# A change to a kernel

A Trainium2 kernel in raw Bass. Each change is traced through the code before it is run; then its result is given, and at the end why.

## The inputs

From the reference program:

~~~python
D_MODEL = 2048
BATCH = 1
SEQ = 256
DEPTH = 1
HEAD_DIM = 64
N_MIX_HEADS = D_MODEL // HEAD_DIM
A_HEADS = 3 * N_MIX_HEADS // 8
B_GROUPS = N_MIX_HEADS // 4
C_HEADS = N_MIX_HEADS - A_HEADS - B_GROUPS
A_WIDTH = A_HEADS * HEAD_DIM
B_WIDTH = B_GROUPS * HEAD_DIM
C_WIDTH = C_HEADS * HEAD_DIM
D_MIX = A_WIDTH + B_WIDTH + C_WIDTH
DILATED_PATTERNS = ((128, 1), (512, 4), (2048, 16))
BLOCK = 128
REL_BUCKETS = 32
REL_MAX_DISTANCE = 2048
CHUNK = 128
W_LORA = 64
A_LORA = 64
G_LORA = 256
C_LORA = W_LORA + A_LORA + G_LORA
C_IN_COLS = 3 * C_WIDTH + C_LORA
RWKV_GN_EPS = 64e-5
MEM_TOKENS = 256
MEM_HEADS = 4
MEM_HEAD_DIM = 128
MEM_INNER = MEM_HEADS * MEM_HEAD_DIM
D_FF = 5632
CONV_WIDTH = 3
IN_COLS = 3 * A_WIDTH + 2 * B_WIDTH + C_IN_COLS
NORM_EPS = 1e-6
NEG_INF = -1e30
DEPTH_2 = 2
HEAD_DIM_2 = 128
WINDOW = 128
RMS_EPS = 1e-6
NEG_INF_2 = -1e30
SWA_HEADS = 8
SWA_KV_HEADS = 2
SWA_WIDTH = SWA_HEADS * HEAD_DIM_2
SWA_KV_WIDTH = SWA_KV_HEADS * HEAD_DIM_2
def setup_inputs(seed=0):
    out = dict(first_inputs(seed))
    for name, value in second_inputs(seed + 1).items():
        if name != "x":
            out[name + "_2"] = value
    return out
def setup_inputs(seed=0):
    import zlib
    import numpy as np
    out = dict(_drawn_inputs(seed))
    spreads = {}
    factors = {'rwkv_a0': 3.366,
     'rwkv_k_k': 8.0,
     'rwkv_ln_bias': 8.0,
     'ffn_conv_b': 7.701,
     'norm_g_2': 8.0,
     'swa_sink_2': 8.0,
     'mla_q_norm_2': 8.0,
     'mla_w_uq_2': 3.237,
     'mla_kv_norm_2': 8.0,
     'diff_lambda_2': 2.766,
     'diff_subln_2': 8.0,
     'final_norm_2': 2.865}
    for name, (base, spread) in spreads.items():
        noise = np.random.default_rng([zlib.crc32(name.encode()), seed]).standard_normal(out[name].shape)
        drawn = base * np.exp(spread * noise) if base else spread * noise
        out[name] = jnp.asarray(drawn.astype(out[name].dtype))
    for name, factor in factors.items():
        out[name] = (out[name] * factor).astype(out[name].dtype)
    return out
~~~

## The kernel

This version passes the check below. Parts that the changes do not touch are left out, as marked.

~~~python
from contextlib import ExitStack
import math
import numpy as np
import concourse.bass as bass
from concourse import mybir
F32 = mybir.dt.float32
F32R = mybir.dt.float32r
I32 = mybir.dt.int32
ALU = mybir.AluOpType
ACT = mybir.ActivationFunctionType
AX = mybir.AxisListType
P = 128
S = 256
TB = S // P
D = 2048
KB = D // P
HD = 64
A_H, B_G, C_H = 12, 8, 12
A_W, B_W, C_W = A_H * HD, B_G * HD, C_H * HD
CB = C_W // P
M_H, M_D = 4, 128
M_I = M_H * M_D
D_FF = 5632
FB = D_FF // P
REL = 32
EPS, GN_EPS = 1e-6, 64e-5
NEG = -1e30
BIG = 1e30
LAYERS = 2
Z_COLS = 3 * A_W + 2 * B_W + 3 * C_W + 384
W2_COLS = 5824
L2_HALF = 32
PARAM_BLOCKS = [("g_mix", 16), ("g_mem", 16), ("g_ffn", 16), ("g_src", 16), ("g_l0", 16), ("g_l1", 16),
# ... lines 34 to 39 left out
N_PARAM = _n
class Program:
    ENGINES = ("pe", "act", "dve", "pool", "sp")
    def __init__(self, nc, ctx):
        self.queue = {e: [] for e in self.ENGINES}
        self.done = {e: ctx.enter_context(nc.semaphore(f"done_{e}")) for e in self.ENGINES}
        self.count = dict.fromkeys(self.ENGINES, 0)
        self.dma_sems = {}
        self.nc, self.ctx = nc, ctx
    def wait(self, engine, *after):
        for token in flat(after):
            self.queue[engine].append(lambda e, i, t=token: e.wait_ge(t[0], t[1]))
    def do(self, engine, fn, *after):
        self.wait(engine, *after)
        self.count[engine] += 1
        self.queue[engine].append(lambda e, i: fn(e).then_inc(self.done[engine], 1))
        return (self.done[engine], self.count[engine])
    def quiet(self, engine, fn, *after):
        self.wait(engine, *after)
        self.queue[engine].append(lambda e, i: fn(e))
    def dma(self, engine, out, in_, name, *after):
        if name not in self.dma_sems:
            self.dma_sems[name] = [self.ctx.enter_context(self.nc.semaphore(name)), 0]
        entry = self.dma_sems[name]
        entry[1] += 16
        self.wait(engine, *after)
        self.queue[engine].append(lambda e, i: e.dma_start(out, in_).then_inc(entry[0], 16))
        return (entry[0], entry[1])
    def all_done(self):
        return [(self.done[e], self.count[e]) for e in self.ENGINES if self.count[e]]
    def loop(self, n, bodies):
        for engine, body in bodies.items():
            def run(e, _i, body=body):
                with e.Fori(0, n) as i:
                    body(e, i)
            self.queue[engine].append(run)
    def once(self, i, bodies):
        for engine, body in bodies.items():
            self.queue[engine].append(lambda e, _i, body=body: body(e, i))
def flat(x):
    for t in x:
        if t is None:
            continue
        if isinstance(t, tuple) and len(t) == 2 and isinstance(t[1], int):
            yield t
        else:
            yield from flat(t)
def hybrid_two_blocks(nc, I, out):
    with ExitStack() as ctx:
        def sb(name, shape, dt=F32):
            return ctx.enter_context(nc.sbuf_tensor(name, shape, dt))
        prog = Program(nc, ctx)
        do, quiet, dma, wait = prog.do, prog.quiet, prog.dma, prog.wait
# ... lines 93 to 101 left out
        ARENA = 22400
        arena = sb("arena", [P, ARENA])
# ... lines 104 to 107 left out
        PS = ctx.enter_context(nc.psum_tensor("PS", [P, 8, 512], F32))
        def view(t, at, dims):
            n = int(np.prod(dims))
            v = t[:, at:at + n]
            if len(dims) == 1:
                return v
            names = "abcd"[:len(dims)]
            return v.rearrange(f"p ({' '.join(names)}) -> p {' '.join(names)}",
                               **{c: d for c, d in zip(names[1:], dims[1:])})
        def sp_(at, *dims):
            return view(spare, at, dims)
        def ar(at, *dims):
            return view(arena, at, dims)
        def sd(at, *dims):
            return view(side, at, dims)
        def par(name, k=0):
            return params[:, PARAM_AT[name] + k:PARAM_AT[name] + k + 1]
        def bcast(name, at, n):
            return bass.AP(I[name].tensor, at, [[0, P], [1, n]])
        small_at = [0]
        def col(n):
            a = small_at[0]
            small_at[0] += n
            assert small_at[0] <= 512
            return small[:, a:a + n]
        sem = {n: ctx.enter_context(nc.semaphore(n)) for n in
# ... lines 134 to 136 left out
        right_landed = [ctx.enter_context(nc.semaphore(f"right_landed{j}")) for j in range(4)]
        LO_CREDIT, UNIT_CREDIT, EVAC_CREDIT = 4, 2, 2
        state = {"unit": 0, "group": 0, "left": None}
        def load_unit(e, U, slot, dst_dims, src):
            e.wait_ge(sem["lo_made"], U + 1)
            dst = raw[:, slot, :dst_dims[0] * dst_dims[1]].rearrange("p (k n) -> p k n", k=dst_dims[0])
            if isinstance(src, tuple):
                half = dst_dims[1] // 2
                e.dma_start(dst[:, :, half:], src[1]).then_inc(right_landed[slot], 16)
                dst, src = dst[:, :, :half], src[0]
            e.dma_start(dst, src).then_inc(landed[slot], 16)
        def split_hi(e, U, quad, slot, n):
            e.wait_ge(landed[slot], quad * 16 + 16)
            e.wait_ge(sem["unit_used"], U + 1)
            e.activation(w_hi[:, slot % 2, :n], raw[:, slot, :n], ACT.Copy).then_inc(sem["hi_made"], 1)
        def split_lo(e, U, slot, n):
            e.wait_ge(sem["hi_made"], U + 1)
            e.tensor_tensor(w_lo[:, slot % 2, :n], raw[:, slot, :n],
                            w_hi[:, slot % 2, :n].bitcast(F32), ALU.subtract).then_inc(sem["lo_made"], 1)
        def three_pass(e, ps, l_hi, l_lo, r_hi, r_lo, start, stop, skip=False):
            e.matmul(ps, l_hi, r_hi, start=start, stop=False, skip_group_check=skip)
            e.matmul(ps, l_hi, r_lo, start=False, stop=False, skip_group_check=skip)
            return e.matmul(ps, l_lo, r_hi, start=False, stop=stop, skip_group_check=skip)
        def products(name, src, n_groups, evac_act, evac_dve, tok_cols=None, ch_cols=None, n_cols=512,
                     units=4, kb_per_unit=4, after=(), rolled=True, evac_after=(), finish=None, halves=False, more=False,
                     taken_before=False, fill=None):
            U0, G0 = state["unit"], state["group"]
            state["unit"] += units * n_groups
# ... lines 165 to 170 left out
            def group(g, parity, U, quad, first_slot):
                bank = [2 * parity, 2 * parity + 1]
                def sp(e):
                    for j in range(units):
                        load_unit(e, U + j, (first_slot + j) % 4, (kb_per_unit, n_cols), src(g, j))
                def act(e, j):
                    if halves:
                        e.wait_ge(right_landed[j], g * 16 + 16)
                    split_hi(e, U + j, quad, (first_slot + j) % 4, n)
                def dve(e, j):
                    split_lo(e, U + j, (first_slot + j) % 4, n)
# ... lines 182 to 215 left out
                def evac(e, which):
                    e.wait_ge(sem["unit_used"], UNIT_CREDIT + U + units)
                    fn, b = (evac_act, 0) if which == "act" else (evac_dve, 1)
                    fn(e, g, parity if finish else PS[:, bank[b], :]).then_inc(sem[which + "_evac"], 1)
                def end(e, which):
                    if finish:
                        finish[which](e, g, parity)
                return {"sp": sp, "act": act, "dve": dve, "pe": pe, "evac": evac, "end": end}
            def at(g):
                U = U0 + units * g
                return group(g, (G0 + g) % 2, U, U // 4, U % 4)
            def splitter(which):
                def one(e, g, grp, prev):
                    for j in range(units):
                        grp[which](e, j)
                        if j == min(1, units - 1) and prev is not None:
                            prev["evac"](e, which)
                    if prev is not None:
                        prev["end"](e, which)
                return one
            if fill:
                assert not rolled and units > 1
                for g in range(n_groups):
                    grp, prev = at(g), at(g - 1) if g else before
                    prog.once(0, {"sp": lambda e, i, q=grp: q["sp"](e)})
                    for j in range(units):
                        prog.once(0, {"pe": lambda e, i, q=grp, j=j: q["pe"](e, (j,)),
                                      "act": lambda e, i, q=grp, j=j: q["act"](e, j),
                                      "dve": lambda e, i, q=grp, j=j: q["dve"](e, j)})
                        if j == 1 and prev is not None:
                            prog.once(0, {w: lambda e, i, w=w, q=prev: q["evac"](e, w) for w in ("act", "dve")})
                            assert not finish
                        next(fill, None)
                last_group = at(n_groups - 1)
            elif units == 1:
                for g in range(n_groups):
                    grp, prev = at(g), at(g - 1) if g else before
                    prog.once(0, {"sp": lambda e, i, q=grp: q["sp"](e), "pe": lambda e, i, q=grp: q["pe"](e),
                                  "act": lambda e, i, g=g, q=grp, p=prev: splitter("act")(e, g, q, p),
                                  "dve": lambda e, i, g=g, q=grp, p=prev: splitter("dve")(e, g, q, p)})
                last_group = at(n_groups - 1)
            else:
                for which in ("act", "dve"):
                    prog.once(0, {which: lambda e, i, w=which: splitter(w)(e, 0, at(0), before)})
                prog.once(0, {"sp": lambda e, i: at(0)["sp"](e), "pe": lambda e, i: at(0)["pe"](e)})
                pairs = (n_groups - 1) // 2 if rolled else 0
                if pairs < 2:
                    pairs = 0
                def body(engine):
                    def run(e, i):
                        for k in range(2):
                            g = i * 2 + (1 + k)
                            U = i * (2 * units) + (U0 + units * (1 + k))
                            quad = i * 2 + (U0 // 4 + 1 + k)
                            grp = group(g, (G0 + 1 + k) % 2, U, quad, U0 % 4)
                            if engine in ("act", "dve"):
                                Up = i * (2 * units) + (U0 + units * k)
                                gp = i * 2 + k
                                prev = group(gp, (G0 + k) % 2, Up, quad, U0 % 4)
                                splitter(engine)(e, g, grp, prev)
                            else:
                                grp[engine](e)
                    return run
                if pairs:
                    prog.loop(pairs, {en: body(en) for en in ("sp", "pe", "act", "dve")})
                for g in range(1 + 2 * pairs, n_groups):
                    grp, prev = at(g), at(g - 1)
                    prog.once(0, {"sp": lambda e, i, q=grp: q["sp"](e), "pe": lambda e, i, q=grp: q["pe"](e),
                                  "act": lambda e, i, g=g, q=grp, p=prev: splitter("act")(e, g, q, p),
                                  "dve": lambda e, i, g=g, q=grp, p=prev: splitter("dve")(e, g, q, p)})
                last_group = at(n_groups - 1)
            if more:
                state["left"] = last_group
            else:
                prog.once(0, {w: lambda e, i, w=w, q=last_group: (q["evac"](e, w), q["end"](e, w))
                              for w in ("act", "dve")})
            G1, U1 = (G0, U0) if taken_before else (state["group"], state["unit"])
            return [(sem["act_evac"], EVAC_CREDIT + G1), (sem["dve_evac"], EVAC_CREDIT + G1),
                    (sem["unit_used"], UNIT_CREDIT + U1)]
        def w_cols(w, col0, stride=512, n_cols=512):
            v = w.rearrange("(k p) n -> p k n", p=P)
            return lambda g, j: v[:, 4 * j:4 * j + 4, bass.ds(g * stride + col0, n_cols)]
        def evac_pair(dst_a, dst_b):
            def act(e, g, bank):
                d = dst_a(g)
                return e.activation(d, bank[:, :_n(d)], ACT.Copy)
            def dve(e, g, bank):
                d = dst_b(g)
                return e.tensor_copy(d, bank[:, :_n(d)])
            return act, dve
        def _n(ap):
            return int(np.prod(ap.shape[1:]))
        def to_tokens(dst, col0):
            return evac_pair(lambda g: dst[:, 0, bass.ds(g * 512 + col0, 512)],
                             lambda g: dst[:, 1, bass.ds(g * 512 + col0, 512)])
        def to_channels(at, blk0):
            return evac_pair(lambda g: arena[:, bass.ds(g * 1024 + (at + blk0 * S), 512)],
                             lambda g: arena[:, bass.ds(g * 1024 + (at + blk0 * S + 512), 512)])
        rs = {"n": 0}
        work_bank_free = {b: [] for b in (4, 5, 6, 7)}
        bank_turn = [0]
        def next_bank():
            b = 4 + bank_turn[0] % 4
            bank_turn[0] += 1
            return b
        def fence_banks():
            f = prog.all_done()
            for b in work_bank_free:
                work_bank_free[b] = list(f)
            return f
        lanes = [dict(bank=2 * n, tbank=2 * n + 1, s=sp_(1024 * n, 512), p=sp_(1024 * n + 512, 512),
                      stat=(col(2), col(2), col(2)), free=[]) for n in range(4)]
        def run_lanes(jobs, on=lanes):
            jobs = list(jobs)
            running = [(lane, None) for lane in on]
            while running:
                nxt = []
                for lane, job in running:
                    if job is None:
                        if not jobs:
                            continue
                        job = jobs.pop(0)(lane)
                    nxt.append((lane, None if next(job, "end") == "end" else job))
                running = nxt
        def rstd_of(ssq, out_col, width, eps, n, after):
            t = do("dve", lambda e: e.tensor_scalar(out_col, ssq, 1.0 / width, eps, ALU.mult, ALU.add), after)
            t = do("dve", lambda e: e.reciprocal(out_col, out_col), t)
            return do("act", lambda e: e.activation(out_col, out_col, ACT.Sqrt), t)
        def sum_squares(src, junk, after, psum=False):
            ssq = col(2)
            if psum:
                return ssq, [do("act", lambda e, t=t: e.activation(junk(t), src(t), ACT.Square,
                                                                   accum_out=ssq[:, t:t + 1]), after)
                             for t in range(TB)]
            a = do("act", lambda e: e.activation(junk(0), src(0), ACT.Square, accum_out=ssq[:, 0:1]), after)
            b = do("dve", lambda e: e.scalar_tensor_tensor(out=junk(1), in0=src(1), scalar=1.0, in1=src(1),
                                                           op0=ALU.mult, op1=ALU.mult,
                                                           accum_out=ssq[:, 1:2]), after)
            return ssq, [a, b]
        def to_h(src, gain, after, n_blocks=KB, dst=None):
            hi, lo = dst or (h_hi, h_lo)
            made = []
            for n in range((n_blocks + 1) // 2):
                b = next_bank()
                ks = [k for k in (2 * n, 2 * n + 1) if k < n_blocks]
                wait("pe", *after, *work_bank_free[b])
                for k in ks:
                    for t in range(TB):
                        fn = (lambda e, k=k, t=t, b=b: e.transpose(
                            PS[:, b, ((k % 2) * 2 + t) * P:((k % 2) * 2 + t + 1) * P],
                            src[:, t, k * P:(k + 1) * P], ident[:, :]))
                        tok = do("pe", fn) if (k, t) == (ks[-1], TB - 1) else quiet("pe", fn)
                free = []
                if gain is None:
                    m = len(ks) * S
                    dh = hi[:, ks[0]:ks[-1] + 1, :].rearrange("p k n -> p (k n)")
                    dl = lo[:, ks[0]:ks[-1] + 1, :].rearrange("p k n -> p (k n)")
                    a = do("act", lambda e, b=b, dh=dh, m=m: e.activation(dh, PS[:, b, :m], ACT.Copy), tok, after)
                    v = do("dve", lambda e, b=b, dh=dh, dl=dl, m=m: e.tensor_tensor(
                        dl, PS[:, b, :m], dh.bitcast(F32), ALU.subtract), a)
                    free, made = [a, v], made + [a, v]
                else:
                    half = {k: PS[:, b, (k % 2) * S:(k % 2 + 1) * S] for k in ks}
                    for k in ks:
                        a = do("act", lambda e, k=k, p=half[k]: e.activation(hi[:, k, :], p, ACT.Copy,
                                                                             scale=gain(k)), tok, after)
                    for k in ks:
                        v = do("dve", lambda e, k=k, p=half[k]: e.scalar_tensor_tensor(
                            out=lo[:, k, :], in0=p, scalar=gain(k), in1=hi[:, k, :].bitcast(F32),
                            op0=ALU.mult, op1=ALU.subtract), a)
                    free, made = [a, v], made + [a, v]
                work_bank_free[b] = free
            return [made[-1], made[-2]]
        def norm_to_h(src, scaled, gain, after):
            ssq, t = sum_squares(lambda t: src[:, t, :], lambda t: scaled[:, t, :], after)
            rstd = col(2)
            t = rstd_of(ssq, rstd, D, EPS, 2, t)
            out_t = []
            for tb in range(TB):
                out_t.append(do("dve", lambda e, tb=tb: e.tensor_scalar(
                    scaled[:, tb, :], src[:, tb, :], rstd[:, tb:tb + 1], None, ALU.mult), t))
            return to_h(scaled, gain, [out_t, after])
        def add_normed(y, g_bcast, junk, after, psum=False):
            ssq, t = sum_squares(y, junk, after, psum)
            rstd = col(2)
            t = rstd_of(ssq, rstd, D, EPS, 2, t)
            last = []
            for tb in range(TB):
                a = do("dve", lambda e, tb=tb: e.scalar_tensor_tensor(
                    out=junk(tb), in0=y(tb), scalar=rstd[:, tb:tb + 1], in1=g_bcast, op0=ALU.mult,
                    op1=ALU.mult), t)
                last.append(do("dve", lambda e, tb=tb: e.tensor_tensor(
                    x[:, tb, :], x[:, tb, :], junk(tb), ALU.add), a))
            return last
        Z_QK, Z_V, Z_B, Z_C = 0, 3072, 4608, 6656
        CAT = 12032
        K_MEM, V_MEM = 16128, 17152
        HANKEL = 18176
        GAINS = 20352
        cat = ar(CAT, TB, D)
        gains = ar(GAINS, D)
        t_mem = dma("act", ar(0, TB, D), I["mem"][0].rearrange("(t p) d -> p t d", p=P), "mem_in")
        wait("sp", t_mem)
        dma("act", params[:, :], I["params"], "consts")
        dma("act", ident[:, :], I["ident"], "consts")
        t_const = dma("act", exch[:, :], I["exch"], "consts")
        for engine, name, n in (("sp", "lo_made", LO_CREDIT), ("pe", "unit_used", UNIT_CREDIT),
                                ("act", "act_evac", EVAC_CREDIT), ("dve", "dve_evac", EVAC_CREDIT)):
            prog.queue[engine].append(lambda e, i, s=sem[name], n=n: e.sem_inc(s, n))
        TBL, ONEHOT, WROW = 21248, 21264, 21648
        t_one = do("dve", lambda e: e.memset(arena[32:33, TBL:TBL + A_H], 1.0))
        dma("act", arena[0:REL, TBL:TBL + A_H], I["rel_bias_table"], "rel_in")
        t_rel = dma("act", arena[0:REL + 1, ONEHOT:ONEHOT + 384], I["onehot"], "rel_in")
        t_h = norm_to_h(ar(0, TB, D), cat, lambda k: par("g_src", k), [t_mem, t_const])
        kv = w_cols(I["mem_wkv"][0], 0)
        products("mem_k", kv, 1, *to_channels(K_MEM, 0), ch_cols=(0, 512), after=t_h, more=True)
        b = next_bank()
        t = do("pe", lambda e, b=b: e.matmul(PS[0:A_H, b, 0:384], arena[0:REL + 1, TBL:TBL + A_H],
                                        arena[0:REL + 1, ONEHOT:ONEHOT + 384], start=True, stop=True),
               t_one, t_rel, work_bank_free[b])
        t = do("dve", lambda e, b=b: e.tensor_copy(arena[0:A_H, WROW:WROW + 384], PS[0:A_H, b, 0:384]), t)
        work_bank_free[b] = [t]
        scratch = I["scratch"]
        t = dma("act", scratch, arena[0:A_H, WROW:WROW + 384], "rel_out", t)
        hankel = ar(HANKEL, A_H, S)
        t_hankel = dma("act", hankel, bass.AP(scratch.tensor, 0, [[1, P], [384, A_H], [1, S]]), "rel_back", t)
        t_x = dma("sp", x[:, :, :], I["x"][0].rearrange("(t p) d -> p t d", p=P), "x_in")
        kv2 = w_cols(I["mem_wkv"][0], M_I)
        v_mem = ar(V_MEM, TB, M_I)
        t_used = products("mem_v", kv2, 1, *to_tokens(v_mem, 0), tok_cols=(0, 512))
        t_h = norm_to_h(x, cat, lambda k: par("g_mix", k), [t_x, t_used])
        w_in = I["w_in"][0]
        z_v, z_b = ar(Z_V, TB, A_W), ar(Z_B, TB, 2 * B_W)
        def vb(t):
            def f(e, g, bank):
                if t == 0:
                    e.activation(z_v[:, t, 512:768], bank[:, 0:256], ACT.Copy)
                    return e.activation(z_b[:, t, 0:256], bank[:, 256:512], ACT.Copy)
                e.tensor_copy(z_v[:, t, 512:768], bank[:, 0:256])
                return e.tensor_copy(z_b[:, t, 0:256], bank[:, 256:512])
            return f
        products("bc", w_cols(w_in, 3 * A_W + 768), 1,
                 lambda e, g, bank: e.activation(ar(Z_C, 512), bank, ACT.Copy),
                 lambda e, g, bank: e.tensor_copy(z_b[:, :, 768:1024],
                                                  bank.rearrange("p (t n) -> p t n", t=TB)),
                 tok_cols=(0, 256), ch_cols=(256, 256), after=t_h, evac_after=t_h, more=True)
        C0 = 3 * A_W + 2 * B_W
        products("c", w_cols(w_in, C0 + 256), 4, *to_channels(Z_C, 2), ch_cols=(0, 512), more=True)
        products("c_end", w_cols(w_in, C0 + 256 + 2048, n_cols=384), 1,
                 *evac_pair(lambda g: ar(Z_C + 18 * S, 512), lambda g: ar(Z_C + 20 * S, 256)),
                 ch_cols=(0, 384), n_cols=384, more=True)
        t_c_out = products("vb", w_cols(w_in, 2 * A_W + 512), 1, vb(0), vb(1), tok_cols=(0, 512), more=True,
                           taken_before=True)
        zc = ar(Z_C, 21, S)
        vt = cat[:, :, A_W + B_W:]
        def shift(k0, k1, turn):
            diff, z = ar(CAT + 1024 * turn, k1 - k0, S), zc[:, k0:k1, :]
            t1 = do("dve", lambda e: e.tensor_tensor(diff[:, :, 1:], z[:, :, :S - 1], z[:, :, 1:], ALU.subtract),
                    t_c_out, t_shift)
            t2 = do("dve", lambda e: e.tensor_scalar(diff[:, :, 0:1], z[:, :, 0:1], -1.0, None, ALU.mult))
            yield
            for k in range(k0, k1):
                t = do("dve", lambda e, k=k: e.scalar_tensor_tensor(
                    out=zc[:, k, :], in0=diff[:, k - k0, :], scalar=par("mu", k), in1=zc[:, k, :],
                    op0=ALU.mult, op1=ALU.add), t1, t2)
            t_shift[:] = [t]
            yield
        def v_to_tokens(n, b):
            wait("pe", t_shift, work_bank_free[b])
            for k in range(2):
                for t_ in range(TB):
                    fn = lambda e, k=k, t_=t_: e.transpose(
                        PS[:, b, (t_ * 2 + k) * P:(t_ * 2 + k + 1) * P],
                        zc[:, 12 + 2 * n + k, t_ * P:(t_ + 1) * P], ident[:, :])
                    t = do("pe", fn) if k and t_ else quiet("pe", fn)
            yield
            t = do("act", lambda e: e.activation(
                vt[:, :, 2 * n * P:(2 * n + 2) * P], PS[:, b, :].rearrange("p (t n) -> p t n", t=TB),
                ACT.Copy), t, t_shift)
            work_bank_free[b] = [t]
            t_v.append(t)
            yield
        def prepare_c():
            for turn, (k0, k1) in enumerate(((18, 21), (15, 18), (12, 15), (0, 4), (4, 8), (8, 12))):
                yield from shift(k0, k1, turn % 2)
            t_act.append(do("act", lambda e: e.activation(zc[0:HD, 18, :], zc[0:HD, 18, :], ACT.Tanh), t_shift))
            yield
            t_act.append(do("act", lambda e: e.activation(zc[:, 19:21, :], zc[:, 19:21, :], ACT.Sigmoid), t_shift))
            yield
            for n in range(CB // 2):
                yield from v_to_tokens(n, next_bank())
        SW, SBIAS = 21248, 22272
        ln_gain = cat[:, 1, 0:B_W]
        dma("act", ar(SW, B_G, P), I["sgu_w"][0].rearrange("g i j -> i g j"), "sgu_in", t_hankel)
        dma("act", ar(SBIAS, B_G), I["sgu_b_t"], "sgu_in")
        t_sg = dma("act", ln_gain, bcast("sgu_norm_gain", 0, B_W), "sgu_in", t_h)
        def norm_part(c0, w, junk, after):
            ssq, t = sum_squares(lambda t_: cat[:, t_, c0:c0 + w], junk, after)
            rstd = col(2)
            t = rstd_of(ssq, rstd, w, EPS, 2, t)
            return [do("dve", lambda e, t_=t_: e.tensor_scalar(
                cat[:, t_, c0:c0 + w], cat[:, t_, c0:c0 + w], rstd[:, t_:t_ + 1], None, ALU.mult), t)
                for t_ in range(TB)]
        def spatial_gating():
            wt = ar(SW, B_G, P)
            t = [do("act", lambda e, t_=t_: e.activation(z_b[:, t_, :], z_b[:, t_, :], ACT.Gelu_apprx_tanh), t_b_out)
                 for t_ in range(TB)]
            mean, var = col(2), col(2)
            yield
            t1 = [do("dve", lambda e, t_=t_: e.tensor_reduce(mean[:, t_:t_ + 1], z_b[:, t_, B_W:], AX.X, ALU.add), t)
                  for t_ in range(TB)]
            t1 = do("dve", lambda e: e.tensor_scalar(mean, mean, 1.0 / B_W, None, ALU.mult), t1)
            yield
            t1 = [do("dve", lambda e, t_=t_: e.tensor_scalar(z_b[:, t_, B_W:], z_b[:, t_, B_W:],
                                                             mean[:, t_:t_ + 1], None, ALU.subtract), t1)
                  for t_ in range(TB)]
            yield
            ssq, t1 = sum_squares(lambda t_: z_b[:, t_, B_W:], lambda t_: cat[:, t_, A_W:A_W + B_W], t1)
            yield
            t1 = rstd_of(ssq, var, B_W, EPS, 2, t1)
            yield
            t1 = [do("dve", lambda e, t_=t_: e.scalar_tensor_tensor(
                out=z_b[:, t_, B_W:], in0=z_b[:, t_, B_W:], scalar=var[:, t_:t_ + 1], in1=ln_gain,
                op0=ALU.mult, op1=ALU.mult), t1, t_sg) for t_ in range(TB)]
            yield
            t_w = []
            for n in range(2):
                yield from mixing_matrices(n, next_bank(), wt, t_w)
            for n in range(2):
                yield from mix_groups(n, next_bank(), wt, [t_w, t1])
            yield
            norm_part(A_W, B_W, lambda t_: z_b[:, t_, 0:B_W], [t_gated_b])
            yield
        def mixing_matrices(n, b, wt, made):
            part = wt[:, 4 * n:4 * n + 4, :]
            wait("pe", t_sg, work_bank_free[b])
            for g in range(4):
                fn = lambda e, g=g: e.transpose(PS[:, b, g * P:(g + 1) * P], part[:, g, :], ident[:, :])
                t = do("pe", fn) if g == 3 else quiet("pe", fn)
            yield
            t = do("act", lambda e: e.activation(part.rearrange("p g i -> p (g i)"), PS[:, b, :], ACT.Copy), t)
            work_bank_free[b] = [t]
            made.append(do("pool", lambda e: e.affine_select(
                out=part, in_=part, compare_op=ALU.is_ge, fill=0.0, base=0, pattern=[[0, 4], [1, P]],
                channel_multiplier=-1), t))
            yield
        t_gated_b = []
        def mix_groups(n, b, wt, after):
            wait("pe", after, work_bank_free[b])
            for g in range(4):
                fn = lambda e, g=g: e.matmul(
                    PS[:, b, g * P:(g + 1) * P], wt[:, 4 * n + g, :],
                    z_b[:, :, B_W + (4 * n + g) * HD:B_W + (4 * n + g + 1) * HD], start=True, stop=True)
                t = do("pe", fn) if g == 3 else quiet("pe", fn)
            yield
            c0, w = A_W + 4 * n * HD, 4 * HD
            bias = ar(SBIAS, B_G)[:, 4 * n:4 * n + 4].unsqueeze(2).to_broadcast([P, 4, HD])
            for t_ in range(TB):
                t = do("dve", lambda e, t_=t_: e.tensor_tensor(
                    cat[:, t_, c0:c0 + w].rearrange("p (g n) -> p g n", g=4),
                    PS[:, b, :].rearrange("p (g t n) -> p g t n", g=4, t=TB)[:, :, t_, :], bias, ALU.add),
                    t, t_shift, t_sg)
                t_gated_b.append(do("dve", lambda e, t_=t_: e.tensor_tensor(
                    cat[:, t_, c0:c0 + w], cat[:, t_, c0:c0 + w], z_b[:, t_, 4 * n * HD:4 * n * HD + w],
                    ALU.mult), t))
            work_bank_free[b] = [t]
            yield
        t_shift, t_act, t_v, t_b_out = [], [], [], []
        def fillers():
            yield from prepare_c()
            yield from spatial_gating()
        fill = fillers()
        t_b_out += products("b1", w_cols(w_in, 3 * A_W + 256), 1, *to_tokens(z_b, 256), tok_cols=(0, 512), more=True,
                            rolled=False, fill=fill)
        products("qk", w_cols(w_in, 0), 3, *to_channels(Z_QK, 0), ch_cols=(0, 512), more=True, rolled=False,
                 fill=fill)
        t_z = products("v0", w_cols(w_in, 2 * A_W), 1, *to_tokens(z_v, 0), tok_cols=(0, 512), rolled=False,
                       fill=fill)
        for _ in fill:
            pass
        t_tanh, t_sig = t_act
        zqk = ar(Z_QK, 12, S)
        def dilated_head(h, lane):
            rows = slice(HD * (h % 2), HD * (h % 2) + HD)
            bank, tbank, free = lane["bank"], lane["tbank"], lane["free"]
            p_, pt_ = lane["p"][:, 0:384], lane["s"][:, 0:384]
            nm, den, _ = lane["stat"]
            blk, kblk = zqk[:, h // 2, :], zqk[:, 6 + h // 2, :]
            wait("pe", t_z, t_hankel, free)
            for t_, (o, w) in enumerate(((0, P), (P, S))):
                quiet("pe", lambda e, t_=t_, o=o, w=w: e.matmul(
                    PS[:, bank, o:o + w], blk[rows, t_ * P:(t_ + 1) * P], kblk[rows, 0:w], start=True, stop=False))
                t_s = do("pe", lambda e, o=o, w=w: e.matmul(
                    PS[:, bank, o:o + w], exch[:, :], hankel[:, h, S - w:S], start=False, stop=True))
            yield
            t1 = do("dve", lambda e: e.tensor_reduce(nm[:, 0:1], PS[:, bank, 0:P], AX.X, ALU.max), t_s, free)
            t2 = do("dve", lambda e: e.tensor_reduce(nm[:, 1:2], PS[:, bank, P:384], AX.X, ALU.max))
            t3 = do("dve", lambda e: e.tensor_scalar(nm, nm, -0.125, None, ALU.mult), t1, t2)
            t_e = [do("act", lambda e, t_=t_, o=o, w=w: e.activation(
                p_[:, o:o + w], PS[:, bank, o:o + w], ACT.Exp, bias=nm[:, t_:t_ + 1], scale=0.125,
                accum_out=den[:, t_:t_ + 1]), t3, free) for t_, (o, w) in enumerate(((0, P), (P, S)))]
            yield
            wait("pe", t_e)
            for o in range(3):
                fn = lambda e, o=o: e.transpose(PS[:, tbank, o * P:(o + 1) * P], p_[:, o * P:(o + 1) * P], ident[:, :])
                t_t = do("pe", fn) if o == 2 else quiet("pe", fn)
            yield
            t_r = do("dve", lambda e: e.reciprocal(den, den), t_e)
            t_c = do("act", lambda e: e.activation(pt_, PS[:, tbank, 0:384], ACT.Copy), t_t)
            yield
            wait("pe", t_c)
            vp = slice((h // 2) * P, (h // 2) * P + P)
            quiet("pe", lambda e: e.matmul(PS[:, bank, 0:P], pt_[:, 0:P], z_v[:, 0, vp], start=True, stop=True))
            quiet("pe", lambda e: e.matmul(PS[:, bank, P:2 * P], pt_[:, P:2 * P], z_v[:, 0, vp], start=True, stop=False))
            t_o = do("pe", lambda e: e.matmul(PS[:, bank, P:2 * P], pt_[:, 2 * P:3 * P], z_v[:, 1, vp], start=False,
                                              stop=True))
            yield
            done = [do("dve", lambda e, t_=t_: e.tensor_scalar(
                cat[:, t_, h * HD:(h + 1) * HD], PS[:, bank, t_ * P + (h % 2) * HD:t_ * P + (h % 2) * HD + HD],
                den[:, t_:t_ + 1], None, ALU.mult), t_o, t_r) for t_ in range(TB)]
            lane["free"] = [t_o, t_c, done]
        f = fence_banks()
        for lane in lanes:
            lane["free"] = [t_z, f]
        run_lanes([lambda lane, h=h: dilated_head(h, lane) for h in range(A_H)])
        fence_banks()
        t_a = norm_part(0, A_W, lambda t_: sd(t_ * 4096, A_W), prog.all_done())
        fence = prog.all_done()
        wait("sp", fence)
        LORA, GUP = 18176, 18944
        MASKS, YT = 0, 3332
        LE = 21056
        dma("sp", arena[0:HD, LORA:LORA + C_W], I["rwkv_w_up"][0], "lora_in")
        dma("sp", arena[HD:P, LORA:LORA + C_W], I["rwkv_a_up"][0], "lora_in")
        dma("sp", ar(GUP, 2, C_W), I["rwkv_g_up"][0].rearrange("(k p) n -> p k n", p=P), "lora_in")
        dma("sp", ar(MASKS, 1282), I["masks"], "lora_in")
        t_lora = dma("sp", arena[:, 1284:1796].bitcast(I32), I["pair_mask"], "lora_in")
        level_mask = lambda l: ar(MASKS + P * l, P)
        level0_t = ar(MASKS + 7 * P, P)
        head_sum = ar(MASKS + 8 * P, P)
        head_two = ar(MASKS + 9 * P, 2)
        pair_mask = arena[:, 1284:1796].bitcast(I32)
        all_ones = ar(MASKS + 9 * P + 2, P)
        yt = ar(YT, TB, C_W)
        one_minus_ka, bonus = col(CB), col(2 * C_H)
        t_ka = do("dve", lambda e: e.tensor_scalar(one_minus_ka, params[:, PARAM_AT["k_a"]:PARAM_AT["k_a"] + CB],
                                                   -1.0, 1.0, ALU.mult, ALU.add), fence)
        bonus3 = bonus.rearrange("p (t h) -> p t h", t=TB)
        RATE = math.exp(-0.5)
        sets = [dict(mats=sd(0, 4, 4, P), kk=sd(2048, S), a=sd(2304, S), bt=sd(2560, S), r=sd(2816, 2, P),
                     sa=sd(3072, 2, P), s1=sd(3328, HD), X=sd(3392, 4, P), XT=sd(3904, 4, P), U=sd(4416, 4, P),
                     banks=(4, 5), L=ar(LE, S), E=ar(LE + S, S)),
                dict(mats=sd(4928, 4, 4, P), kk=sd(6976, S), a=sd(7232, S), bt=sd(7488, S),
                     r=ar(20480, 2, P), sa=ar(20736, 2, P), s1=sd(7744, HD), X=ar(4868, 4, P), XT=ar(5380, 4, P),
                     U=ar(5892, 4, P), banks=(6, 7), L=ar(LE + 2 * S, S), E=ar(LE + 3 * S, S)),
                dict(mats=sp_(0, 4, 4, P), kk=sp_(2048, S), a=sp_(2304, S), bt=sp_(2560, S), r=sp_(2816, 2, P),
                     sa=sp_(3072, 2, P), s1=sp_(3328, HD), X=sp_(3392, 4, P), XT=sp_(3904, 4, P), U=sp_(4416, 4, P),
                     banks=(0, 1), L=sp_(4928, S), E=sp_(5184, S))]
        fence = prog.all_done()
        for st in sets:
            st["zeroed"] = do("pool", lambda e, m=st["mats"]: e.memset(m, 0.0), fence)
            st["free"] = []
        bc4 = lambda m: m.unsqueeze(1).to_broadcast([P, 4, P])
        cols2 = {}
        def rwkv_block(b, st):
            A, B = st["banks"]
            mats, X, XT, U, kk, a, L, E = (st[n] for n in ("mats", "X", "XT", "U", "kk", "a", "L", "E"))
            bt, R, SA, S1 = st["bt"], st["r"], st["sa"], st["s1"]
            r, k = zc[:, b, :], zc[:, CB + b, :]
            u0, u1 = U[:, 0:2, :].rearrange("p i t -> p (i t)"), U[:, 2:4, :].rearrange("p i t -> p (i t)")
            bs = slice(b * P, (b + 1) * P)
            free = st["free"]
            t = do("pe", lambda e: e.matmul(PS[:, A, 0:S], arena[0:HD, LORA + b * P:LORA + (b + 1) * P],
                                           zc[0:HD, 18, :], start=True, stop=True), t_lora, t_tanh, free)
            t = do("pe", lambda e: e.matmul(PS[:, A, S:2 * S], arena[HD:P, LORA + b * P:LORA + (b + 1) * P],
                                            zc[HD:P, 18, :], start=True, stop=True), t)
            t_s = do("act", lambda e: e.activation(E, PS[:, A, 0:S], ACT.Sigmoid, bias=par("w0", b)), t, free)
            t_a_ = do("act", lambda e: e.activation(a, PS[:, A, S:2 * S], ACT.Sigmoid, bias=par("a0", b)))
# ... lines 694 to 718 left out
            if st["banks"] not in cols2:
                cols2[st["banks"]] = (col(2), col(2), col(1))
            plus, minus, end = cols2[st["banks"]]
            mid = L.rearrange("p (c t) -> p c t", c=TB)[:, :, 63]
            t1 = do("dve", lambda e: e.tensor_scalar(plus, mid, RATE, None, ALU.mult), t_l, free)
            t2 = do("dve", lambda e: e.tensor_scalar(minus, mid, -RATE, None, ALU.mult))
            t3 = do("dve", lambda e: e.tensor_scalar(end, L[:, P - 1:P], -RATE, plus[:, 0:1], ALU.mult, ALU.add), t1)
            t3 = do("dve", lambda e: e.tensor_tensor(end, end, minus[:, 1:2], ALU.add), t3, t2)
            t_end = do("act", lambda e: e.activation(end, end, ACT.Exp), t3)
            t_f = [do("act", lambda e, c=c: e.activation(E[:, c * P:(c + 1) * P], L[:, c * P:(c + 1) * P], ACT.Exp,
                                                         scale=RATE, bias=minus[:, c:c + 1]), t1, t2)
# ... lines 730 to 744 left out
            for i in range(4):
                c, h = i // 2, i % 2
                rows, cs, bank = slice(HD * h, HD * h + HD), slice(c * P, c * P + P), (A, B)[h]
                wait("pe", t_be, t_ka_, t_rh, t_al, bank_read[bank])
                for n, (l, rr) in enumerate(((a, kk), (a, r), (k, kk), (k, r))):
                    fn = lambda e, n=n, l=l, rr=rr, rows=rows, cs=cs, bank=bank: e.matmul(
                        PS[:, bank, n * P:(n + 1) * P], l[rows, cs], rr[rows, cs], start=True, stop=True)
# ... lines 752 to 817 left out
            t_st = [do("act", lambda e, h=h: e.activation(
                S1[HD * h:HD * h + HD, :], PS[HD * h:HD * h + HD, B, HD * h:HD * h + HD], ACT.Copy,
                scale=end[HD * h:HD * h + HD, :]), t, t_end) for h in range(2)]
            yield
            t_sa1 = solve(1, t_st)
# ... lines 823 to 841 left out
        LNG, LNB = 1536, 2304
        dma("sp", sd(LNG, C_W), bcast("rwkv_ln_gain", 0, C_W), "ln_in", fence)
        t_ln = dma("sp", sd(LNB, C_W), bcast("rwkv_ln_bias", 0, C_W), "ln_in")
        NH = TB * C_H
# ... lines 846 to 864 left out
        HC = C_W // 2
        wait("pe", fence)
        for t_ in range(TB):
            for n in range(2):
                for k in range(2):
                    fn = lambda e, t_=t_, n=n, k=k: e.matmul(
                        PS[:, 4 + 2 * t_ + n, 0:HC], zc[:, 19 + k, t_ * P:(t_ + 1) * P],
                        gup[:, k, n * HC:(n + 1) * HC], start=k == 0, stop=k == 1)
                    t_g = do("pe", fn) if k else quiet("pe", fn)
        for t_ in range(TB):
            for n in range(2):
                t_c = do("dve", lambda e, t_=t_, n=n: e.tensor_tensor(
                    cat[:, t_, A_W + B_W + n * HC:A_W + B_W + (n + 1) * HC], yv[:, t_, n * HC:(n + 1) * HC],
                    PS[:, 4 + 2 * t_ + n, 0:HC], ALU.mult), t, t_g)
        fence = fence_banks()
        t_gain = dma("sp", gains, bcast("sandwich_gains", 1 * D, D), "gains_in", fence)
        def mix_gain(k):
            return par("attn_gain", k) if k < 6 else par("sgu_gain", k - 6) if k < 10 else 1.0
# ... lines 883 to 887 left out
        def attend(n, pairs, scale, v, put, bias=None, sink=None, after=()):
            def head(h, lane):
# ... lines 890 to 894 left out
                for t_ in range(TB):
                    for m, (q, k) in enumerate(ops):
                        t_s = do("pe", lambda e, t_=t_, q=q, k=k, m=m: e.matmul(
                            PS[:, bank, t_ * S:(t_ + 1) * S], q[:, t_ * P:(t_ + 1) * P], k, start=m == 0,
# ... lines 899 to 945 left out
        def put_in(dst):
            return lambda h, t_, ps, rden, after: do("dve", lambda e: e.tensor_scalar(
                dst[:, t_, h * P:(h + 1) * P], ps, rden, None, ALU.mult), after)
# ... lines 949 to 962 left out
        CONV = 16128
        conv = ar(CONV, 2, 4, S)
        ff = {n: ctx.enter_context(nc.semaphore(n)) for n in ("taps", "gelu_made", "gated")}
        GATED_CREDIT = 2
        prog.queue["dve"].append(lambda e, i: e.sem_inc(ff["gated"], GATED_CREDIT))
        G0 = state["group"]
        def channel(name, g, half, c, j=0):
            at_ = PARAM_AT[name] + (j * 2 + half) * FB + c
            return params[:, bass.ds(g * 2 + at_, 1)]
        def up_act(e, g, parity):
            e.wait_ge(ff["gated"], g + 1)
            for m in range(4):
                half, c = m // 2, m % 2
                last = e.activation(conv[:, parity, m, :], PS[:, 2 * parity + half, c * S:(c + 1) * S], ACT.Identity,
                                    scale=channel("conv_w", g, half, c, 2), bias=channel("conv_b", g, half, c))
            return last
# ... lines 979 to 992 left out
        def gate_act(e, g, parity):
            e.wait_ge(sem["dve_evac"], EVAC_CREDIT + G0 + g + 1)
            e.activation(conv[:, parity, 0:2, :], conv[:, parity, 0:2, :], ACT.Gelu_apprx_tanh)\
             .then_inc(ff["gelu_made"], 1)
        def gate_dve(e, g, parity):
            e.wait_ge(ff["gelu_made"], g + 1)
            flat2 = lambda a: a.rearrange("p c n -> p (c n)")
            e.tensor_tensor(act_ff[:, bass.ds(g * (2 * S), 2 * S)], flat2(conv[:, parity, 0:2, :]),
                            flat2(conv[:, parity, 2:4, :]), ALU.mult).then_inc(ff["gated"], 1)
# ... lines 1002 to 1012 left out
            def sp(e):
                for j in range(4):
                    load_unit(e, U + j, j, (1, 2048), w_down[:, bass.ds(q * 4 + j, 1), :])
            def rows(j):
                return act_ff[:, bass.ds(q * (4 * S) + j * S, S)]
            def act(e):
                for j in range(4):
                    e.wait_ge(sem["unit_used"], U + j + 1)
                    e.activation(h_hi[:, j % 2, :], rows(j), ACT.Copy).then_inc(ff_hi, 1)
                    split_hi(e, U + j, quad, j, 2048)
            def dve(e):
                for j in range(4):
                    e.wait_ge(ff_hi, q * 4 + j + 1)
                    e.tensor_tensor(h_lo[:, j % 2, :], rows(j), h_hi[:, j % 2, :].bitcast(F32), ALU.subtract)\
                     .then_inc(ff_lo, 1)
                    split_lo(e, U + j, j, 2048)
            def pe(e):
                for j in range(4):
                    s = j % 2
                    e.wait_ge(ff_lo, q * 4 + j + 1)
                    e.wait_ge(sem["lo_made"], LO_CREDIT + U + j + 1)
                    for t in range(TB):
                        for n in range(4):
                            ws = slice(n * 512, (n + 1) * 512)
                            last = three_pass(e, PS[:, 4 * t + n, :], h_hi[:, s, t * P:(t + 1) * P],
                                              h_lo[:, s, t * P:(t + 1) * P], w_hi[:, s, ws], w_lo[:, s, ws],
                                              first and j == 0, final and j == 3)
                    last.then_inc(sem["unit_used"], 1)
            return {"sp": sp, "act": act, "dve": dve, "pe": pe}
        ff_hi, ff_lo = (ctx.enter_context(nc.semaphore(n)) for n in ("ff_hi", "ff_lo"))
# ... lines 1043 to 1046 left out
        NQ = FB // 4
# ... lines 1048 to 1059 left out
        ZT, ZTOK = 0, 4608
        NT_COLS = 3520
        zt2, ztok = ar(ZT, 18, S), ar(ZTOK, TB, NT_COLS)
        W_UQ, W_UKV, DIST, DISTM = 16128, 18432, 20480, 20992
        SINK, LAM, SUBLN, TRIG, INV, POS = 21504, 21512, 21768, 21896, 22024, 22056
# ... lines 1065 to 1101 left out
        AV, AG, CQ, CKV, KR, BG, CV, CG = 0, 256, 1280, 1664, 1920, 1984, 2496, 3008
        MQ, MK, MV, QRT, KRT, CQT, CKVT = 3072, 4096, 5120, 6144, 6656, 6912, 7680
        slopes = lambda n: [2.0 ** (-8.0 * (i + 1) / n) for i in range(n)]
        t_prev = [t_xn]
        def second_layer(layer, t_prev):
# ... lines 1107 to 1129 left out
            SC = P ** -0.5
# ... lines 1131 to 1158 left out
            QR, ROT, TMP = 0, 640, 1408
# ... lines 1160 to 1237 left out
            def put_diff(j, t_, ps, rden, after):
                h, second = j // 2, j % 2
                d = cat[:, t_, 1536 + h * P:1536 + (h + 1) * P]
                if not second:
                    return do("dve", lambda e: e.tensor_scalar(d, ps, rden, None, ALU.mult), after)
                t = do("dve", lambda e: e.tensor_tensor(rden, rden, neg_lam, ALU.mult), after, t_lam)
                return do("dve", lambda e: e.scalar_tensor_tensor(out=d, in0=ps, scalar=rden, in1=d, op0=ALU.mult,
                                                                  op1=ALU.add), t)
            DSC = 64 ** -0.5
# ... lines 1247 to 1250 left out
            NV = TB * 4
# ... lines 1252 to 1272 left out
            def add_rows(e, g, bank):
                xs = x[:, 1, bass.ds(g * 512, 512)]
                return e.tensor_tensor(xs, xs, bank, ALU.add)
# ... lines 1276 to 1281 left out
        FG = 4096
# ... lines 1283 to 1297 left out
            def run(e, name=name):
                for f in prog.queue[name]:
                    f(e, 0)
            deco(run)
_DIRECT = ["x", "mem", "rel_bias_table", "sandwich_gains", "w_in", "w_out", "sgu_norm_gain", "sgu_w",
# ... lines 1303 to 1336 left out
def kernel(**inputs):
    import concourse.bacc as _bacc
    from concourse.bass_utils import run_bass_kernel_spmd as _run
    a = {n: np.asarray(v) for n, v in inputs.items()}
    g = a["sandwich_gains"][0]
# ... lines 1342 to 1350 left out
    for name, v in laid.items():
        v = np.ascontiguousarray(v)
        arrays[f"in_{name}"] = v
        aps[name] = nc.dram_tensor(f"in_{name}", v.shape, mybir.dt.from_np(v.dtype), kind="ExternalInput").ap()
    aps["scratch"] = nc.dram_tensor("bias_rows", (A_H, 384), F32, kind="Internal").ap()
    out = nc.dram_tensor("out_0", (1, S, D), F32, kind="ExternalOutput").ap()
# ... lines 1357 to 1360 left out
~~~

## The check

Each version is built for the chip and then run in the instruction-level simulator with its race detector on. The run must end, and the outputs must be finite and agree with the reference within bounds. A version can fail by a data race, a semaphore race, a deadlock, NaN or inf, wrong values, a read of memory that it has not written, or a refusal by the build. The simulator fills memory that was never written with NaN and refuses most reads of bytes that still belong to an earlier tile.

## Change 1, to the kernel above

~~~diff
--- before.py
+++ after.py
@@ -325,6 +325,10 @@
             return f
         lanes = [dict(bank=2 * n, tbank=2 * n + 1, s=sp_(1024 * n, 512), p=sp_(1024 * n + 512, 512),
                       stat=(col(2), col(2), col(2)), free=[]) for n in range(4)]
+        def side_by_side(*jobs):
+            while jobs:
+                jobs = [job for job in jobs if next(job, "end") != "end"]
+                yield
         def run_lanes(jobs, on=lanes):
             jobs = list(jobs)
             running = [(lane, None) for lane in on]
@@ -518,6 +522,7 @@
                 for t_ in range(TB)]
         def spatial_gating():
             wt = ar(SW, B_G, P)
+            yield
             t = [do("act", lambda e, t_=t_: e.activation(z_b[:, t_, :], z_b[:, t_, :], ACT.Gelu_apprx_tanh), t_b_out)
                  for t_ in range(TB)]
             mean, var = col(2), col(2)
@@ -581,12 +586,10 @@
             work_bank_free[b] = [t]
             yield
         t_shift, t_act, t_v, t_b_out = [], [], [], []
-        def fillers():
-            yield from prepare_c()
-            yield from spatial_gating()
-        fill = fillers()
+        fill = prepare_c()
         t_b_out += products("b1", w_cols(w_in, 3 * A_W + 256), 1, *to_tokens(z_b, 256), tok_cols=(0, 512), more=True,
                             rolled=False, fill=fill)
+        fill = side_by_side(fill, spatial_gating())
         products("qk", w_cols(w_in, 0), 3, *to_channels(Z_QK, 0), ch_cols=(0, 512), more=True, rolled=False,
                  fill=fill)
         t_z = products("v0", w_cols(w_in, 2 * A_W), 1, *to_tokens(z_v, 0), tok_cols=(0, 512), rolled=False,
~~~

### Trace

1. The hunks in order.
 - Hunk 1 adds the generator `side_by_side`, which steps each job once per turn and drops ended jobs. It touches no buffer.
 - Hunk 2 adds a bare `yield` at the head of `spatial_gating`, before the Gelu on `z_b`.
 - Hunk 3 makes `fill = prepare_c()` for "b1", then `fill = side_by_side(fill, spatial_gating())` for "qk" and "v0". The drain `for _ in fill` stays. Shared places: `cat`, work banks 4 to 7, `t_shift`.

2. Generator mechanics. `fill` is passed by value to each `products` call, and the b1 call runs `next(fill, None)` four times (units=4). `side_by_side` then holds the same partly run `prepare_c`. A job yielding None gives `None != "end"`, so it stays; an ended one is dropped. "qk" gives 12 turns, "v0" 4, and the drain finishes both. `t_tanh, t_sig = t_act` still sees two entries.

3. Is `t_b_out` filled before the Gelu reads it? `t_b_out += products("b1", ...)` completes before `side_by_side` exists, and `spatial_gating` starts in qk's first turn. Its values are captured at `do` time, so the list is full: act_evac and dve_evac at EVAC_CREDIT + G1, and unit_used at UNIT_CREDIT + U1.

4. Does the b1 evacuation stand in the queue before the Gelu waits for it? b1 has `more=True`, so its evac is emitted in qk at g=0, `if j == 1`. In the loop, j=0 emits its bodies, then `next(fill)`: turn 1, where gating only yields (the new `yield`). At j=1 the evac of b1 is queued on act and dve, then `next(fill)`: turn 2 emits the Gelu on act. The wait on act_evac thus follows the act increment on its own queue; the dve evac is queued likewise and needs only unit_used from b1's matmuls. No deadlock; the new `yield` exists for this.

5. `prepare_c` positions. Six shifts of two yields each give 12, then tanh, sigmoid, and three `v_to_tokens` of two yields each: 20 yields. b1 consumes 4 (shifts 18–21 and 15–18). Turn 1 is shift (12,15) first half; turns 1–8 finish the shifts; 9 tanh, 10 sigmoid, 11–16 v_to_tokens.

6. `cat` overlap. The shift `diff` is `ar(CAT + 1024*turn, k1-k0, S)`: words 0–767 or 1024–2047 of the arena from CAT, with up to 1024 words at 4 blocks. `cat` is [TB, 2048], so these are `cat[:,0,0:2048]`, written through the (8,12) shift at turn 7. Gating writes `cat[:, t_, A_W:A_W+B_W]` = columns 768–1279 of both rows: row 0 words 768–1279. Turns with diff of four blocks: (0,4) turn%2=1, (4,8) turn 0 covering 0–1023, (8,12) covering 1024–2047. These overlap 768–1279.

7. Which gating turn writes there? Turn 2 Gelu, 3 mean, 4 subtract, 5 sum_squares with junk `cat[:, t_, A_W:A_W + B_W]`, 6 rstd, 7 gain multiply. At turn 5, `a` is an act Square writing row 0 words 768–1279, waiting only on `t1` (dve subtracts emitted in turn 4). Row 1 is written by dve, outside the diffs.

8. Shift timetable: (12,15) turns 1–2, (0,4) 3–4, (4,8) 5–6, (8,12) 7–8. In turn 5, `prepare_c` goes first: dve emits t1 of shift (4,8) writing diff words 0–1023 with the first-half subtract. Then act's Square junk writes words 768–1279. In turn 6 dve's scalar_tensor_tensor for k=7 reads diff block 3, words 768–1023. Is act ordered after that read? Act's Square waits on the turn-4 subtract only, and earlier act waits are on older tokens. Is dve ordered after act? The k loop waits only on t1, t2. Nothing orders these.

9. Does a wait in turn 6 help? `prepare_c` steps before gating, so the k reads are emitted before `rstd_of`, whose wait on the Square comes later. Act's Square and dve's diff write/read of words 768–1023 are therefore unordered: a write/write and write/read conflict between engines. Intervening product bodies add hi_made/lo_made links: in turn 5 (qk g=1, j=0) they precede the fill; split j=1 on act comes after the Square. Also, Square may start as soon as the subtract completes, while t1 of shift runs on dve.

10. Formerly, gating's Square came after all shifts on dve, through `t1` from dve subtracts emitted after them. That ordering came from sequence and is now gone. If the Square lands between the diff write and k=7's read, `zc` block 7 becomes finite wrong data.

11. Other sharing. Gating's `ln_gain` is row 1, columns 0–511, outside the diffs. `v_to_tokens` writes `cat[:, :, 1280:]` from turn 12 and waits `t_shift`. `mix_groups` also waits `t_shift`. Banks: `next_bank()` is called when each generator starts. Gating takes one at turns 8, 10, 12, 14, `prepare_c` at 11, 13, 15; reuse waits on `work_bank_free[b]`, and four slots in rotation outlast two-turn holds.

12. Weighing: the act Square junk against the dve shift diff of blocks 4–7 is unordered on every schedule, and the race detector should report it. Wrong values would be a possible later effect. The forecast is a data race.

Verdict before the run: it fails with a data race (chance of passing: 6 in 100).

### Result

The version failed with a data race.

~~~text
RaceCondition: Single-core race (core 0)
WRITE(arena) without proper synchronization with prior op WRITE(arena) which is Activation instruction #106, but this WRITE is only synchronized with Activation instructions through #105.
Prior Instruction I-13805 : ACT Activation wait:S[done_dve]>=70 out=[dt.float32@arena_set+12800:[[22400, 128], [1, 512]], dt.float32@small_set+36:[[512, 128], [1, 1]]] in=[dt.float32@arena_set+5120:[[22400, 128], [1, 512]], 0, 1, 0] func=ActivationFunctionType.Square  update:S[done_act]++1
Current Instruction I-17374 : DVE TensorTensor wait:S[done_dve]>=68 out=[dt.float32@arena_set+12033:[[22400, 128], [256, 4], [1, 255]]] in=[dt.float32@arena_set+7680:[[22400, 128], [256, 4], [1, 255]], dt.float32@arena_set+7681:[[22400, 128], [256, 4], [1, 255]]] op=AluOpType.subtract  update:S[done_dve]++1
~~~

## Trying a fix

Steps 8 and 9 found it: Activation #106 is the Square into `arena` 12800–13311, and the DVE subtract writing from 12033 is shift (4,8), waiting only for `done_dve` 68. Giving `diff` words outside columns 768–1279 removes the overlap and keeps the interleaving.

~~~diff
--- before.py
+++ after.py
@@ -474,5 +474,5 @@
         vt = cat[:, :, A_W + B_W:]
         def shift(k0, k1, turn):
-            diff, z = ar(CAT + 1024 * turn, k1 - k0, S), zc[:, k0:k1, :]
+            diff, z = ar(CAT + (A_W + B_W) * turn, k1 - k0, S), zc[:, k0:k1, :]
             t1 = do("dve", lambda e: e.tensor_tensor(diff[:, :, 1:], z[:, :, :S - 1], z[:, :, 1:], ALU.subtract),
                     t_c_out, t_shift)
@@ -501,5 +501,5 @@
             yield
         def prepare_c():
-            for turn, (k0, k1) in enumerate(((18, 21), (15, 18), (12, 15), (0, 4), (4, 8), (8, 12))):
+            for turn, (k0, k1) in enumerate(((18, 21), (15, 18), (12, 15), (0, 3), (3, 6), (6, 9), (9, 12))):
                 yield from shift(k0, k1, turn % 2)
             t_act.append(do("act", lambda e: e.activation(zc[0:HD, 18, :], zc[0:HD, 18, :], ACT.Tanh), t_shift))
~~~

Three-block shifts need 768 words, so `diff` occupies row 0 columns 0–767 or 1280–2047, clear of the gating columns and of `ln_gain` in row 1. All 21 blocks are still shifted once. `v_to_tokens` overwrites 1280–2047 only after the last `t_shift`. Two more yields move the bank turns, but two-turn holds still fit four banks. The remaining risk is another unordered access between the interleaved jobs, which this race hid; none is visible. Chance of passing: 88 in 100.

The patched version passed the check.

The run confirms that the reported write pair is gone and that no further fault shows in the interleaved jobs; it was not run on a chip. The patch cures the fault: the interleaving stays, and no wait is added. It gives up the four-block shifts. No run tested either edit alone. The try's "waiting only for `done_dve` 68" leaves out `t_c_out`: the first subtract waits on `t_c_out, t_shift`, and neither covers the Square.

## Why change 1 failed

Two engines that write the same words need a wait between them. The rule is the message's; the Trainium skill's architecture overview adds that engines run in parallel and that unsynchronised access to the same memory is a real hazard. `fillers` supplied the order before. A chip could be harmed: a Square landing after the diff write would leave squares for k = 7 to read (not run).

The trace in hindsight. The forecast was right. Steps 7 and 8 decided it, putting the Square and the diff write of blocks 4–7 in turn 5.

Step 8's "Nothing orders these", asked of the k = 7 read, and step 9's "diff write/read of words 768–1023 are therefore unordered" are false for the read. In turn 6 DVE first runs `split_lo` for j=1, whose `e.wait_ge(sem["hi_made"], U + 1)` needs the `split_hi` queued on ACT behind the Square. Of that shift's accesses only DVE's two writes of `diff`, `t1` and `t2`, are unordered with the Square; the message reports the first.

Step 4 rests on the left-out binding of `before`, but its "No deadlock" is borne out: the patched version keeps the same place for the Gelu and ran to its end.

To carry over. When two instruction sequences that ran one after the other are interleaved, list the ranges each reads and writes and check that every overlapping pair, on one engine too, where at least one is a write, is still ordered: on different engines by a wait or a chain of waits, and on one engine often by a wait as well, since the old sequence may have been the only order.
